# A change to a kernel

A Trainium2 kernel in Tile. Each change is traced through the code before it is run; then its result is given, and at the end why.

## The inputs

From the reference program:

~~~python
D_MODEL = 2048
BATCH = 1
SEQ = 512
DEPTH = 1
DEC_BATCH = 8
DEC_SEQ = 1
PAST_LEN = 256
PAGE_SIZE = 128
M_HEADS = 4
M_DK = 128
M_DV = 256
F_HEADS = 8
F_DH = 128
D_FF = 5632
CONV_W = 3
CHUNK = 128
Q_BLOCK = 128
NORM_EPS = 1e-6
M_QK = M_HEADS * M_DK
M_V = M_HEADS * M_DV
F_W = F_HEADS * F_DH
SPLIT_SIZES = (M_QK, M_QK, M_V, M_V, M_HEADS, M_HEADS, F_W, F_W, F_W, F_HEADS, D_MODEL, D_MODEL)
SPLIT_POINTS = tuple(sum(SPLIT_SIZES[:i + 1]) for i in range(len(SPLIT_SIZES) - 1))
P_IN = sum(SPLIT_SIZES)
IDX_M_FORGET = 5
IDX_F_FORGET = 9
kernel_name = 'hybrid_mlstm_fox_convffn_adaln_step'
~~~

The reference program's inputs, by name, type and shape:

~~~text
x_prompt: float32 [1, 512, 2048]
x_sample: float32 [8, 1, 2048]
c_prompt: float32 [1, 2048]
c_sample: float32 [8, 2048]
cache_k: float32 [1, 20, 128, 8, 128]
cache_v: float32 [1, 20, 128, 8, 128]
cache_logf: float32 [1, 20, 128, 8]
page_table: int32 [8, 2]
state_C: float32 [1, 8, 4, 256, 128]
state_n: float32 [1, 8, 4, 128]
state_m: float32 [1, 8, 4]
state_conv: float32 [1, 8, 2, 5632]
w_ada: float32 [1, 2048, 12288]
b_ada: float32 [1, 12288]
norm1_w: float32 [1, 2048]
w_in: float32 [1, 2048, 10256]
b_in: float32 [1, 10256]
m_hnorm_w: float32 [1, 1024]
f_qnorm_w: float32 [1, 128]
f_knorm_w: float32 [1, 128]
w_proj_a: float32 [1, 1024, 2048]
w_proj_b: float32 [1, 1024, 2048]
w_out: float32 [1, 2048, 2048]
norm2_w: float32 [1, 2048]
w_ffn_in: float32 [1, 2048, 11264]
conv_w: float32 [1, 3, 5632]
conv_b: float32 [1, 5632]
w_ffn_out: float32 [1, 5632, 2048]
~~~

## The kernel

This version passes the check below. Parts that the changes do not touch are left out, as marked.

~~~python
from contextlib import ExitStack
import numpy as np
import concourse.bass as bass
import concourse.tile as tile
from concourse import mybir
from concourse._compat import with_exitstack
from concourse.masks import make_identity
F32 = mybir.dt.float32
F32R = mybir.dt.float32r
BF16 = mybir.dt.bfloat16
I32 = mybir.dt.int32
AF = mybir.ActivationFunctionType
ALU = mybir.AluOpType
AX = mybir.AxisListType
P = 128
DM = 2048
KC = DM // P
SEQ = 512
NS = 8
N = SEQ + NS
HN = N // 2
NB = SEQ // P
MH = 4
FH = 8
DK = 128
DFF = 5632
KF = DFF // P
EPS = 1e-6
# ... lines 29 to 34 left out
C_ADA = 0
# ... lines 36 to 51 left out
def tile_hybrid_step(ctx: ExitStack, tc: tile.TileContext, I, O):
    nc = tc.nc
    S, V, G, T = nc.scalar, nc.vector, nc.gpsimd, nc.tensor
    cp = ctx.enter_context(tc.tile_pool(name="cp", bufs=1))
    cm = tc.alloc_tile_pool(name="cm", bufs=1, side="right")
    wp = ctx.enter_context(tc.tile_pool(name="wp", bufs=2))
    hp = ctx.enter_context(tc.tile_pool(name="hp", bufs=2 * KC))
    sp = ctx.enter_context(tc.tile_pool(name="sp", bufs=33))
    tp = ctx.enter_context(tc.tile_pool(name="tp", bufs=4))
    pa = ctx.enter_context(tc.tile_pool(name="pa", bufs=2, space=bass.MemoryType.PSUM))
    pm = ctx.enter_context(tc.tile_pool(name="pm", bufs=4, space=bass.MemoryType.PSUM))
# ... lines 63 to 69 left out
    def mconst(shape, name, dt=F32):
        return cm.tile(shape, dt, tag=name, name=name)
    def st(name, dt=F32):
        return sp.tile([P, 528], dt, tag="s", name=nm(name))
    def pt(name, dt=F32):
        return sp.tile([P, 528], dt, tag="p", name=nm(name), bufs=8)
# ... lines 76 to 78 left out
        return pm.tile([P, 512], F32, tag="mm", name=nm(name))
    def acc_ps(name):
        return pa.tile([P, 2, 512], F32, tag="acc", name=nm(name))
    def dram(shape, name):
        return dp.tile(shape, F32, tag=nm(name), name=nm(name))
# ... lines 84 to 88 left out
    nc.sync.dma_start(ct, I["cT"])
# ... lines 90 to 94 left out
    for c in range(KC):
        t = st("x")
        nc.sync.dma_start(t[:, :N], I["xT"][:, c, :])
        xs.append(t)
    ident = const([P, P], "ident")
    make_identity(nc, ident)
    identb = mconst([P, P], "identb", BF16)
    V.tensor_copy(identb, ident)
    ones = const([P, P], "ones")
    V.memset(ones, 1.0)
    mask_m = mconst([P, P], "mask_m")
# ... lines 106 to 108 left out
    mask_f = mconst([P, P], "mask_f", BF16)
# ... lines 110 to 117 left out
    S.dma_start(sv, I["small"])
# ... lines 119 to 122 left out
    sel = mconst([P, FH], "sel", F32R)
    V.tensor_tensor(sel, ident[:, :FH], ident[:, 32:32 + FH], op=ALU.add)
    def raw_tile():
        return wp.tile([P, 1024], F32, tag="raw", name=nm("raw"), bufs=8)
    def wraw(src):
        raw = raw_tile()
# ... lines 129 to 133 left out
    def wtwo(tiles, n):
        turn[0] += 1
        wh, wl = ((more[0] if more and turn[0] % 3 == 0 else wp).tile([P, 1024], F32R, tag=t, name=nm(t))
                  for t in ("wh", "wl"))
        m = n // len(tiles)
        for e, t in enumerate(tiles):
            o = slice(e * m, (e + 1) * m)
            S.copy(wh[:, o], t[:, :m])
            V.tensor_tensor(wl[:, o], t[:, :m], wh[:, o].bitcast(F32), op=ALU.subtract)
        return wh, wl
# ... lines 144 to 149 stand in the diff
    def due():
        calls[0] += 1
        if pending and calls[0] % calls[2] < calls[1]:
            pending.pop(0)()
    def step():
        f = bg.pop(0) if bg else None
        if f:
            f()
    def flush():
        while bg:
            step()
    def dense(src, xs, name, raw=None):
        acc = acc_ps(name)
        K = len(xs)
        assert src.shape[1] == K * P
        if slow:
            slow.pop(0)()
        for k0 in range(0, K, 8):
# ... lines 168 to 170 left out
            for k in range(k0, k0 + n):
                xh, xl = xs[k]
                o = slice((k - k0) * P, (k - k0 + 1) * P)
                for i, (a, b) in enumerate(((wh, xh), (wh, xl), (wl, xh))):
# ... lines 175 to 179 left out
    def split(pool, tag, src, name, n=N, eng=V):
        if pool is hp:
            hi = hp.tile([P, 528], F32R, tag="hl", name=nm(name + "h"))
            lo = hp.tile([P, 528], F32R, tag="hl", name=nm(name + "l"))
        else:
            hi, lo = st(name + "h", F32R), st(name + "l", F32R)
        S.copy(hi[:, :n], src[:, :n])
        eng.tensor_tensor(lo[:, :n], src[:, :n], hi[:, :n].bitcast(F32), op=ALU.subtract)
        return hi, lo
    def parts_of(t):
        return t[:, :HN], t[:, HN:2 * HN]
    def three_of(out, w, c0, x, first, last, **kw):
        for i, (a, b) in enumerate(((w[0], x[0]), (w[0], x[1]), (w[1], x[0]))):
            T.matmul(out, a[:, c0:c0 + P], b, start=(first and i == 0), stop=(last and i == 2), **kw)
    ORDER, ORDER1 = (1, 5, 6, 3, 7, 2, 4), (1, 2, 3, 5, 6, 7, 4)
    class Pair:
        def __init__(self, rows, X, order, early):
            self.rows, self.X, self.order, self.early = rows, X, order, early
# ... lines 198 to 216 left out
        def split(self, n):
            src = {1: (0, 0), 2: (0, 1), 4: (1, 1), 5: 1, 6: 2, 3: 4, 7: 3}[n]
            whole = None if isinstance(src, int) or self.early == 1 else self.s[src]
            halves = self.pieces(src)
            self.w[n] = wtwo(halves if whole is None else [whole], 1024)
        def product(self, n):
# ... lines 223 to 226 left out
            for k in range(8):
                three_of(out, self.w[n], k * P, self.X[n][k], first and k == 0, k == 7, skip_group_check=not first)
            del self.w[n]
        def ahead(self, r):
            if self.early == 2:
                for n in {-2: (1,), -1: (2,), 0: (4,), 1: (3,)}.get(r, ()):
                    self.total(n)
            if r + self.early < 7:
                self.split(self.order[r + self.early])
            if self.early == 1:
                for n in ({-1: (1,), 0: (2,), 1: (4,), 2: (3,)} if self.order == ORDER else
                          {-1: (1, 2), 0: (4,), 2: (3,)}).get(r, ()):
                    self.total(n)
        def take(self, n):
            steady = self.order == ORDER
            if n == 1:
                self.tt = self.temp("tt")
                S.copy(self.tt[:, :HN], self.x)
            if n == (5 if steady else 3):
                S.copy(self.tt[:, HN:N], self.y)
            if n == 5 and not steady:
                V.tensor_tensor(self.tt[:, HN:N], self.y, self.tt[:, HN:N], op=ALU.subtract)
            if n == 6:
                self.tg = self.temp("tg")
                S.copy(self.tg[:, :HN], self.x)
# ... lines 252 to 259 left out
    def run_pairs(units, early, late, start=None):
        loads = {2: {1: ((0, 0),), 2: ((1, 0), (1, 1)), 5: ((0, 1),)},
                 1: {1: ((0, 0),), 3: ((1, 0), (1, 1)), 5: ((0, 1),)}}[early]
        for t in range(-early if start is None else start, 7 * len(units) + 5):
            u, r = divmod(t, 7)
            now, nxt = (units[v] if 0 <= v < len(units) else None for v in (u, u + 1))
            if 0 <= u - 1 < len(units):
                units[u - 1].after(r + 7)
# ... lines 268 to 278 left out
            if now:
                now.product(now.order[r])
    eps = const([P, 1], "eps")
    V.memset(eps, EPS)
    def rsqrt(parts, scale, out=None):
# ... lines 284 to 293 stand in the diff
    def squares(tot, src, eng=G):
        if tot is None:
            tot = pt("tot")
            S.activation(tot[:, :N], src, AF.Square)
        else:
            sq = pt("sq")
            S.activation(sq[:, :N], src, AF.Square)
            eng.tensor_tensor(tot[:, :N], tot[:, :N], sq[:, :N], op=ALU.add)
        return tot
    def parts_r(src, eng=G):
        hi, lo = pt("hi", F32R), pt("lo", F32R)
# ... lines 305 to 307 left out
    def sums_r(parts):
        ps = [mm_ps("ms") for _ in range(2)]
        for z in range(2):
            for i, t in enumerate(parts):
                T.matmul(ps[z][:, :HN], onesr, t[:, z * HN:(z + 1) * HN], start=(i == 0), stop=(i == 1))
        return [(ps[z][:, :HN], z * HN, (z + 1) * HN) for z in range(2)]
    def rows_r(src, n):
        t = st("rows", F32R)
        S.mul(t[:, :SEQ], tri[:, :SEQ], 0.0)
        S.copy(t[:n, :SEQ], src)
        V.tensor_tensor(t[32:32 + n, :SEQ], src, t[:n, :SEQ].bitcast(F32), op=ALU.subtract)
        return t
    def spread(rows, i, name):
        ps = mm_ps(name)
        T.matmul(ps, sel[:, i:i + 1].to_broadcast([P, P]), rows[:, :SEQ], start=True, stop=True)
        return ps
    ada = const([P, 96, 9], "ada")
    def ada_mm(ps, steps, pinned):
        for g, (k, w, first, last) in enumerate(steps):
            ins = T.matmul(ps[32 * g:32 * g + 32, :], cs[:, k, :], w, start=first, stop=last, tile_position=(0, 32 * g))
            if pinned and g == 0:
                tc.keep_in_program_order(ins)
    def ada_out(ps, n):
        sb = cm.tile([P, 512], F32, tag="ads", name=nm("ads"))
        tc.keep_in_program_order(S.copy(sb[:, :n * P], ps[:, :n * P]))
        return sb
    def ada_turn(sb, n):
        p2 = mm_ps("adq")
        for j in range(n):
            T.transpose(p2[:, j * P:(j + 1) * P], sb[:, j * P:(j + 1) * P], ident)
        return p2[:, :n * P].rearrange("p (j g i) -> p j g i", j=n, g=4)
    def wide(c, n):
        return sv[:, c:c + n].unsqueeze(2).to_broadcast([P, n, 9])
    def ada_add_one(c0, n, ncol):
        dst = ada[:, c0:c0 + n, :]
        V.tensor_scalar(dst, dst, 1.0, None, op0=ALU.add)
        V.tensor_tensor(dst, dst, wide(ncol, n), op=ALU.mult)
    class First:
# ... lines 346 to 350 left out
        def load(self, end=KC):
            while self.todo:
# ... lines 353 to 358 left out
                self.todo.pop(0)
                self.room[tag] -= 2
                w, m = n * P, 4 // n
                for which in (SC1, SH1):
                    raw = (hp, sp)[tag == "s"].tile([P, 528], F32, tag=tag, name=nm("ar"))
                    r3 = raw[:, :m * w].rearrange("p (k c) -> p k c", k=m)
                    nc.sync.dma_start(r3, I["w_ada"][k0 * P:(k0 + m) * P, which * DM + c0 * P:which * DM + c0 * P + w]
# ... lines 366 to 368 left out
        def part(self, c0, n, s):
            w = n * P
            if s == 0:
                self.ps = mm_ps("adp")
            steps = []
            for which in (SC1, SH1):
                for k in (2 * s, 2 * s + 1):
                    t, tag = self.raws.pop((c0, which, k))
                    if tag:
                        self.room[tag] += 1
                    steps.append((k, t, s == 0, s == KC // 2 - 1))
            ada_mm(self.ps[:, :w], steps, c0 > 0)
        def finish(self, c0, n):
            t = ada_turn(ada_out(self.ps, n), n)
            for i, which in enumerate((SC1, SH1)):
# ... lines 384 to 391 left out
        def steps(self, c0, n):
            return [lambda s=s: self.part(c0, n, s) for s in range(KC // 2)] + [lambda: self.finish(c0, n)]
    def ada_steps(which):
        box = []
        col0 = which * DM
        def part(k):
            if k == 0:
                box.append(mm_ps("adp"))
            raw = [[wraw(I["w_ada"][i * P:(i + 1) * P, col0 + e * 1024:col0 + (e + 1) * 1024]) for e in range(2)]
                   for i in (k, k + 1)]
            for i in (k, k + 1):
                ada_mm(box[0], [(i, raw[i - k][g // 2][:, g % 2 * 512:(g % 2 + 1) * 512], i == 0, i == KC - 1)
                                for g in range(4)], False)
            if k == KC - 2:
                box.append(ada_out(box[0], 4))
        def last():
            t = ada_turn(box[1], 4)
            c0 = which * 16
            dst = ada[:, c0:c0 + 16, :].rearrange("p (g j) i -> p j g i", g=4)
            bias = wide(C_ADA + c0, 16).rearrange("p (g j) i -> p j g i", g=4)
            for j in range(4):
# ... lines 413 to 419 stand in the diff
        V.tensor_scalar(u[:, :SEQ], u[:, :SEQ], ada[:, a, 0:1], ada[:, b, 0:1], op0=ALU.mult, op1=ALU.add)
        V.tensor_tensor(u[:, SEQ:N], u[:, SEQ:N], ada[:, a, 1:9], op=ALU.mult)
        V.tensor_tensor(u[:, SEQ:N], u[:, SEQ:N], ada[:, b, 1:9], op=ALU.add)
        return split(hp, "hl", u, "h", eng=eng)
    def scaled(dst, src, c, sc, halves=(0, 1)):
        a = sc * 16 + c
# ... lines 426 to 435 left out
    def load_group():
        if groups:
            c0, j0, m = groups.pop(0)
            raw = raw_tile()
            nc.sync.dma_start(raw[:, :m * NPH * P].rearrange("p (j c) -> p j c", j=m),
                              I["w_in"][j0:j0 + m, :, c0 * P:(c0 + NPH) * P].rearrange("j p c -> p j c"))
            raws.append(raw)
# ... lines 443 to 457 left out
    def first_chunks(c0, n):
        for c in range(c0, c0 + n):
            h.append(modulate_first(xs[c], c, V))
# ... lines 461 to 464 left out
    for i, (c0, n) in enumerate(phases):
# ... lines 466 to 469 left out
        for j in range(NPRE):
            for _ in range(PRE_STEPS):
                first.load()
                if len(steps) > 1:
                    steps.pop(0)()
# ... lines 475 to 502 left out
    NPG = 2
# ... lines 504 to 511 left out
    V.tensor_scalar(ptf, ptf, float(P), iof, op0=ALU.mult, op1=ALU.add)
    idx_l = mconst([P, NS * NPG], "idx_l", I32)
    V.tensor_copy(idx_l, ptf)
    idx_h = []
    for e in range(2):
        t = mconst([P, NS * NPG], f"idxf{e}")
        V.tensor_scalar(t, ptf, 2.0, float(e), op0=ALU.mult, op1=ALU.add)
# ... lines 519 to 521 left out
    def gather(dst, src, idx):
        return G.indirect_dma_start(dst, None, src, bass.IndirectOffsetOnAxis(ap=idx, axis=0))
# ... lines 524 to 527 left out
    acc, gt, _ = w_in("gates")
    S.activation(z2(gt), acc, AF.Identity, bias=col(C_BG))
# ... lines 530 to 560 left out
        ps = mm_ps("ltp")
# ... lines 562 to 578 left out
        mm, m = cm[cur][:MH, :SEQ], cm[1 - cur][:MH, :SEQ]
# ... lines 580 to 583 left out
        S.activation(m, m, AF.Exp, scale=-1.0)
# ... lines 585 to 589 left out
        ps = mm_ps("aTp")
# ... lines 591 to 595 left out
        V.tensor_tensor(msr, igs, lfm, op=ALU.subtract)
        V.tensor_tensor(msr, msr, m0, op=ALU.max)
        V.tensor_tensor(msr, msr, lfm, op=ALU.add)
# ... lines 599 to 605 left out
        ps = mm_ps("scb")
        for hh in range(MH):
# ... lines 608 to 616 left out
        acc, t, n = w_in("m" + kind)
# ... lines 618 to 623 left out
    class Head:
        pass
    def m_decay(H):
        hh = H.i
# ... lines 628 to 634 left out
        H.we = tiny("we")
        S.activation(H.we[:, :NB], aT[:, :, hh], AF.Exp, bias=nmb[:, SEQ - 1:SEQ])
        H.dts = []
# ... lines 638 to 646 left out
        ps = mm_ps("ST")
# ... lines 648 to 659 left out
        ps = mm_ps("qkt")
# ... lines 661 to 665 left out
        H.pr = tiny("pr")
        V.tensor_tensor(H.pr[:, :NS], H.q[:, SEQ:N], H.k[:, SEQ:N], op=ALU.mult)
        V.tensor_tensor(H.pr[:, NS:2 * NS], H.q[:, SEQ:N], n0[:, H.i], op=ALU.mult)
    def m_dots(H):
        hh = H.i
# ... lines 671 to 673 left out
        H.ssc = ssc = tiny("ssc")
        H.sden = sden = tiny("sden")
# ... lines 676 to 685 left out
    def m_values(H, jj):
        ps = mm_ps("vtp")
# ... lines 688 to 691 left out
        vt = st("vt")
# ... lines 693 to 701 left out
    def m_states(H):
        hh = H.i
        Db, Ib = scb[:, hh, 0], scb[:, hh, 1]
        dv = tiny("dv")
        H.cq = cq = tiny("cq")
# ... lines 707 to 735 left out
        H.rd = rd = st("rd")
# ... lines 737 to 740 left out
        V.tensor_tensor(rd, rd, pse, op=ALU.max)
        V.reciprocal(rd, rd)
    def m_num(H, e):
        psn = mm_ps("num")
        o = slice(e * P, (e + 1) * P)
        for j in range(NB - 1):
            three(psn[:, j * P:], [t[:, o] for t in H.vr[j]], H.dts[j], j == 0, False)
        T.matmul(psn[:, 3 * P:], H.vt[3][:, o], H.dts[3], start=False, stop=True)
        t = st("hm")
        V.tensor_tensor(t[:, :SEQ], psn, H.rd[:, :SEQ], op=ALU.mult)
        H.hm.append(t)
        if e == 1:
            H.dts = H.rd = H.vr = None
    def m_keys(H):
        ps = mm_ps("ktp")
        for j in range(NB):
            T.transpose(ps[:, j * P:(j + 1) * P], H.k[:, j * P:(j + 1) * P], ident)
        H.kt = st("kt")
        V.tensor_tensor(H.kt[:, :SEQ].rearrange("p (j c) -> p j c", j=NB), ps.rearrange("p (j c) -> p j c", j=NB),
                        H.we[:, :NB].unsqueeze(2).to_broadcast([P, NB, P]), op=ALU.mult)
    def m_state(H):
        ps = mm_ps("Cp")
        for j in range(NB):
            T.matmul(ps[:, :257], H.kt[:, j * P:(j + 1) * P], H.vt[j], start=(j == 0), stop=(j == NB - 1))
        cpo = st("cpo")
        S.copy(cpo[:, :257], ps[:, :257])
        G.dma_start(O["Cp"][H.i], cpo[:, :257])
        H.kt = H.vt = None
    def m_tokens(H):
# ... lines 770 to 777 left out
        sq = [pt("sq") for _ in range(2)]
        for e in range(2):
            S.activation(sq[e][:, :N], H.hm[e][:, :N], AF.Square)
        V.tensor_tensor(sq[0][:, :N], sq[0][:, :N], sq[1][:, :N], op=ALU.add)
        H.sq = parts_r(sq[0])
    def m_out(H):
        r = rsqrt(sums_r(H.sq), 1.0 / 256)
        for e in range(2):
            t = H.hm[e]
            V.tensor_tensor(t[:, :N], t[:, :N], r[:, :N], op=ALU.mult)
            V.scalar_tensor_tensor(t[:, :N], t[:, :N], col(C_HN + H.i * 2 + e), H.o[e][:, :N],
                                   op0=ALU.mult, op1=ALU.mult)
            ya.append(split(sp, "s", t, "ya"))
        if H.i == MH - 1:
            G.dma_start(O["ns"], nso)
# ... lines 793 to 800 stand in the diff
        H.q = m_proj("q")
        H.k = m_proj("k")
        bg += [None, on(m_decay, H), on(m_rows, H), None, None, None]
        bg += [on(m_scores, H, j) for j in range(NB)] + [on(m_dots, H)]
        H.v = [m_proj("v"), m_proj("v")]
        bg += [None, on(m_values, H, 0), on(m_values, H, 1), on(m_states, H), None, on(m_den, H), None, on(m_bound, H),
               on(m_keys, H), None, None, None, on(m_num, H, 0), None, on(m_num, H, 1), None, on(m_state, H)]
        H.o = [m_proj("o"), m_proj("o")]
        bg += [None] * 12 + [on(m_tokens, H)] + [None] * 6 + [on(m_out, H)]
    dmg = dram([KC, P, N], "dmg")
    def w_gate(j, which):
        i = 1 + 24 + 24 + which * KC + j
        acc = dense(I["w_in"][i], h, "gate")
        sg = st("sgm")
        S.activation(z2(sg), acc, AF.Sigmoid, bias=col(C_BIN + i - 1))
        return sg
    pending += ada_steps(G1)
    calls[1:] = 1, 2
    sgs = []
    while bg:
        sgs.append(w_gate(len(sgs), 0))
    NG = len(sgs)
# ... lines 823 to 827 left out
    def h_sums(i):
        u = [pt("hu") for _ in range(2)]
# ... lines 830 to 832 left out
        V.tensor_tensor(b11, b11, b12, op=ALU.subtract)
        V.tensor_tensor(b12, b22, b12, op=ALU.subtract)
        V.scalar_tensor_tensor(b22, b22, -1.0, b11, op0=ALU.mult, op1=ALU.subtract)
        V.scalar_tensor_tensor(b21, b22, -1.0, b21, op0=ALU.mult, op1=ALU.subtract)
        for n, f in ((5, b11), (6, b22), (7, b12), (4, b21)):
            t = st("hf", F32R) if n in (5, 6) else pt("hf", F32R)
            hX[n][i] = hi, lo = parts_of(t)
            S.copy(hi, f)
# ... lines 841 to 847 stand in the diff
            super().__init__([I["w_in"][49 + g] for g in gates], hX, order, 1)
        def temp(self, name):
            return pt(name)
        def c11(self):
            V.tensor_tensor(self.tt[:, :HN], self.z, self.tt[:, :HN], op=ALU.add)
        def c12(self):
            V.tensor_tensor(self.tg[:, :HN], self.y, self.tg[:, :HN], op=ALU.add)
        def c22(self):
            V.tensor_tensor(self.tt[:, HN:N], self.x, self.tt[:, HN:N], op=ALU.add)
        def out(self, e):
            g = self.gates[e]
            parts = (self.tt[:, :HN], self.tg[:, :HN]) if e == 0 else (self.tg[:, HN:N], self.tt[:, HN:N])
            for z, t in enumerate(parts):
                o = slice(z * HN, (z + 1) * HN)
                if g < KC:
                    V.tensor_tensor(t, t, self.pa[e][:, o], op=ALU.mult)
                G.dma_start((dmg[g] if g < KC else dsg[g - KC])[:, o], t)
        def after(self, r):
            if r > 10:
                return
            b = [col(C_BIN + 48 + g) for g in self.gates]
            if r == 7:
                S.activation(self.tg[:, HN:N], self.x, AF.Sigmoid, bias=b[1], scale=-1.0)
                self.pa = []
                for g in self.gates:
                    self.pa.append(pt("pao") if g < KC else None)
                    if g < KC:
                        nc.sync.dma_start(self.pa[-1][:, :N], dmg[g])
            if r == 8:
                S.activation(self.tt[:, HN:N], self.tt[:, HN:N], AF.Sigmoid, bias=b[1], scale=-1.0)
                S.activation(self.tt[:, :HN], self.tt[:, :HN], AF.Sigmoid, bias=b[0])
                S.activation(self.tg[:, :HN], self.tg[:, :HN], AF.Sigmoid, bias=b[0])
            if r == 9:
                self.out(1)
            if r == 10:
                self.out(0)
                self.__dict__.clear()
    dv = dram([FH, P, N], "dv")
    class ValuePair(GatePair):
        def __init__(self, heads):
            self.heads = heads
            self.chunks = [25 + 3 * hh + 2 for hh in heads]
            Pair.__init__(self, [I["w_in"][i] for i in self.chunks], hX, ORDER, 1)
        def out(self, e):
            hh = self.heads[e]
            parts = (self.tt[:, :HN], self.tg[:, :HN]) if e == 0 else (self.tg[:, HN:N], self.tt[:, HN:N])
            for z, t in enumerate(parts):
                o = slice(z * HN, (z + 1) * HN)
                G.dma_start(dv[hh][:, o], t)
                G.dma_start(O["vT"][:, hh, o], t)
        def after(self, r):
# ... lines 899 to 901 left out
            if r == 7:
                S.activation(self.tg[:, HN:N], self.x, AF.Identity, bias=b[1], scale=-1.0)
            if r == 8:
                S.activation(self.tt[:, HN:N], self.tt[:, HN:N], AF.Identity, bias=b[1], scale=-1.0)
                S.activation(self.tt[:, :HN], self.tt[:, :HN], AF.Identity, bias=b[0])
                S.activation(self.tg[:, :HN], self.tg[:, :HN], AF.Identity, bias=b[0])
            if r == 9:
                self.out(1)
# ... lines 910 to 917 stand in the diff
        if j == KC - 3:
            early = {c: wraw(I["w_pa"][c]) for c in range(j, KC)}
        if j == KC - 2:
            units[0].load((0, 0), (1, 0))
        if j == KC - 1:
            units[0].load((1, 1), (0, 1))
        acc = dense(I["w_pa"][j], ya, "pa", raw=early.pop(j, None))
        if j == KC - 1:
            with tc.high_priority():
                units[0].split(1)
                units[0].total(1)
                units[0].total(2)
        if j < NG:
            t = sgs[j]
            V.tensor_tensor(z2(t), acc, z2(t), op=ALU.mult)
        else:
            t = pt("pao")
            S.copy(z2(t), acc)
# ... lines 936 to 940 left out
    assert not pending
    ya = sgs = t = None
    T, V, S = (Ordered(tc, e) for e in (T, V, S))
# ... lines 944 to 948 left out
    run_pairs(units, 1, {}, 0)
    hX = units = t = None
    T, V, S = nc.tensor, nc.vector, nc.scalar
# ... lines 952 to 955 left out
    lfd = mconst([FH, NS, FH], "lfd")
    V.tensor_tensor(lfd, lfx.unsqueeze(2).to_broadcast([FH, NS, FH]),
                    ident[:FH, :FH].unsqueeze(1).to_broadcast([FH, NS, FH]), op=ALU.mult)
    lg4 = lfg.rearrange("p (b g) h -> p g b h", g=NPG)
# ... lines 960 to 964 left out
    T.matmul(o0, ones[:FH, :], lfd, start=False, stop=True)
    T.matmul(o1, ups[:, :P], lg4[:, 1], start=True, stop=False)
    T.matmul(o1, ones[:FH, :], lfd, start=False, stop=True)
    sbias = mconst([P, NPG, NS, FH], "sbias")
# ... lines 969 to 976 stand in the diff
        r = rsqrt(sums_r(out.sq), 1.0 / DK)
        V.scalar_tensor_tensor(t[:, :N], t[:, :N], w, r[:, :N], op0=ALU.mult, op1=ALU.mult)
# ... lines 979 to 991 stand in the diff
        S.activation(sq[:, :N], t[:, :N], AF.Square)
        H.sq = parts_r(sq)
    def f_values(H):
        V.tensor_copy(vS[:, :, H.i], H.v[:, SEQ:N])
        ps = mm_ps("vtp")
        for j in range(NB):
            T.transpose(ps[:, j * P:(j + 1) * P], H.v[:, j * P:(j + 1) * P], ident)
        H.vt = split(sp, "s", ps, "fv", 3 * P)
        H.last = st("last")
        S.copy(H.last[:, :P], ps[:, 3 * P:])
    def f_forget(H):
        psb = spread(R["nF"], H.i, "nFb")
        H.nf = st("nfb")
        V.tensor_copy(H.nf[:, :SEQ], psb)
    def f_scores(H, i):
        n = (i + 1) * P
        ps = mm_ps("fS")
        if i == 0:
            T.matmul(ps[:, :n], H.q[:, :n], H.k[:, :n], start=True, stop=False)
        else:
            three(ps[:, :n], [t[:, i * P:n] for t in H.qr], [t[:, :n] for t in H.kr], True, False)
        T.matmul(ps[:, i * P:n], identb, mask_f, start=False, stop=True)
        s = st("fs")
# ... lines 1015 to 1017 left out
        S.activation(s[:, :n], s[:, :n], AF.Exp, bias=sm[:, 0:1], accum_out=sm[:, 1:2])
        V.reciprocal(sm[:, 1:2], sm[:, 1:2])
        V.tensor_scalar(s[:, :n], s[:, :n], sm[:, 1:2], None, op0=ALU.mult)
        H.p.append(s)
        if i == NB - 1:
            H.q = H.k = H.v = H.qr = H.kr = H.nf = None
# ... lines 1024 to 1043 stand in the diff
        H.vt = H.last = H.y = None
    def f_proj(H, i):
        wi[0] = 25 + 3 * H.i + i
# ... lines 1047 to 1115 stand in the diff
        T.matmul(ps[:64, 256:257], pqk, ones[:, 0:1], start=True, stop=True)
        sm = tiny("smx")
        V.tensor_reduce(sm[:64, 0:1], ps[:64, :257], axis=AX.X, op=ALU.max)
        V.tensor_scalar(sm[:64, 0:1], sm[:64, 0:1], -1.0, None, op0=ALU.mult)
        S.activation(pp[:64, :257], ps[:64, :257], AF.Exp, bias=sm[:64, 0:1], accum_out=sm[:64, 1:2])
        V.reciprocal(sm[:64, 1:2], sm[:64, 1:2])
        V.tensor_scalar(pp[:64, :257], pp[:64, :257], sm[:64, 1:2], None, op0=ALU.mult)
    def s_weights():
        ps = mm_ps("sPT")
        for g in range(NPG):
            T.transpose(ps[:, g * 64:(g + 1) * 64], pp[:64, g * P:(g + 1) * P], ident[:64, :64])
        T.matmul(ps[:, 128:192], pp[:64, 256:257].to_broadcast([64, P]), ident[:64, :64], start=True, stop=True)
        V.tensor_tensor(yS, ps[:, 128:192].rearrange("p (b h) -> p b h", b=NS), vS, op=ALU.mult)
        G.memset(pp[:, :512], 0.0)
        pz = pp[:, :512].rearrange("p (g b i) -> p g b i", g=NPG, b=NS)
        V.tensor_copy(pz[:, :, :, :FH], ps[:, :128].rearrange("p (g b h) -> p g b h", g=NPG, b=NS))
        W.pz = pz
# ... lines 1133 to 1139 stand in the diff
        if g == 0:
            W.o = mm_ps("sO")
        for b4 in range(4):
            T.matmul(W.o[32 * b4:32 * b4 + 32, :], W.pz[:, g, n // 4 * 4 + b4, :], W.v.pop(n * 4 + b4)[:, :512],
                     start=(g == 0), stop=(g == NPG - 1), tile_position=(0, 32 * b4))
        if g == 1:
            W.ob = pt("ob")
            S.copy(W.ob[:, :512], W.o)
    def s_heads(i):
        bg4, e = divmod(i, 2)
        ob = W.ob
        ps = mm_ps("sOT")
        for h4 in range(4):
            T.transpose(ps[:, h4 * P:(h4 + 1) * P], ob[:, h4 * P:(h4 + 1) * P], ident)
        for h4 in range(4):
            hh = e * 4 + h4
# ... lines 1156 to 1182 stand in the diff
        V.tensor_tensor(lo[:, SEQ:N], yS[:, :, hh], hi[:, SEQ:N].bitcast(F32), op=ALU.subtract)
    h = None
    mX = {n: [None] * 8 for n in range(1, 8)}
    def hl_parts(pool, tag, src, n=N):
        hi, lo = (pool.tile([P, 528], F32R, tag=tag, name=nm("mf")) for _ in range(2))
        S.copy(hi[:, :n], src[:, :n])
        V.tensor_tensor(lo[:, :n], src[:, :n], hi[:, :n].bitcast(F32), op=ALU.subtract)
        return [(hi[:, o:o + HN], lo[:, o:o + HN]) for o in (0, HN)]
    def m_first(i):
        a = mg[i]
        hi, lo = mX[1][i] = parts_of(st("mf", F32R))
        S.copy(hi, a[:, :HN])
        V.tensor_tensor(lo, a[:, :HN], hi.bitcast(F32), op=ALU.subtract)
    def m_forms(i):
        a, b = mg[i], mg[8 + i]
        mX[2][i], mX[3][i] = hl_parts(hp, "hl", b)
        b11, b12, b21, b22 = (t[:, o:o + HN] for t in (a, b) for o in (0, HN))
        V.tensor_tensor(b11, b11, b12, op=ALU.subtract)
        V.tensor_tensor(b12, b22, b12, op=ALU.subtract)
# ... lines 1202 to 1204 left out
        for n, f in ((6, b22), (4, b21)):
            t = (st if i == 7 else pt)("mf", F32R)
            hi, lo = mX[n][i] = parts_of(t)
            S.copy(hi, f)
# ... lines 1209 to 1211 left out
        mg[i] = mg[8 + i] = None
    dx2, dxa = dram([KC, P, N], "dx2"), dram([KC, P, N], "dxa")
    neg = {}
    class AddPair(Pair):
        def fetch(self, src):
            self.x2 = []
            for e in range(2):
                self.x2.append(self.x2_tile())
# ... lines 1220 to 1250 left out
    class WoPair(AddPair):
# ... lines 1252 to 1257 left out
        def ahead(self, r):
            super().ahead(r)
            if r == 0:
                self.fetch(lambda c: I["xT"][:, c, :])
        def done(self, e):
# ... lines 1263 to 1266 left out
            if tot:
                sq = pt("sq")
                S.activation(sq[:, :N], x2[:, :N], AF.Square)
                G.dma_start(tot[0][:, :N], sq[:, :N], accum_op=ALU.add)
            else:
                tot.append(st("tot"))
                S.activation(tot[0][:, :N], x2[:, :N], AF.Square)
            u = pt("u")
# ... lines 1275 to 1295 left out
    units = [WoPair(c) for c in range(0, KC, 2)]
    order = [j for i in range(8) for j in (i, 8 + i)]
    early = {}
    for n, j in enumerate(order):
        if n == KC - 3:
            early = {c: wraw(I["w_pb"][c]) for c in order[n:]}
        if n == KC - 2:
            assert not pending
            flush()
            b0 = SH2 * 16
            V.tensor_tensor(ada[:, b0:b0 + 16, 1:9], ada[:, b0:b0 + 16, 1:9],
                            ada[:, b0:b0 + 16, 0:1].to_broadcast([P, 16, NS]), op=ALU.subtract)
            dsh = tiny("dsh")
            V.tensor_tensor(dsh[:, :8], ada[:, b0 + 8:b0 + 16, 0], ada[:, b0:b0 + 8, 0], op=ALU.subtract)
            negative(G1)
            cm.release()
            cf = tc.alloc_tile_pool(name="cf", bufs=1, side="right")
# ... lines 1313 to 1318 stand in the diff
        if n == KC - 1:
            more.append(cf)
            turn[0] = 0
            with tc.high_priority():
                units[0].split(1)
                units[0].total(1)
                units[0].total(2)
                turn[0] = 2
                units[0].split(2)
        V.tensor_tensor(z2(mg[j]), acc, z2(mg[j]), op=ALU.mult)
        V.tensor_tensor(mg[j][:, :N], mg[j][:, :N], old[:, :N], op=ALU.add)
# ... lines 1330 to 1336 left out
    def products(out, parts, k0, n, xs, zs, last):
        wh, wl = parts
        for k in range(k0, k0 + n):
            xh, xl = xs[k]
            o = slice((k - k0) * P, (k - k0 + 1) * P)
            for i, (a, b) in enumerate(((wh, xh), (wh, xl), (wl, xh))):
                for z in zs:
                    T.matmul(out[z], a[:, o], b[:, z * HN:(z + 1) * HN], start=(k == 0 and i == 0),
                             stop=(k == last and i == 2))
    raws = {}
    def load2(u, o, e):
        raws[u, o, e] = wraw(I["w_fi"][u + o * KF][:, e * 1024:(e + 1) * 1024])
    def parts2(u, o, e):
        return wtwo([raws.pop((u, o, e))], 1024)
    T, V, S = (Ordered(tc, e) for e in (T, V, S))
    xa, ws = [None] * KC, []
    W2 = units[-1]
# ... lines 1354 to 1362 left out
    def half_squares(z):
        a, b = z * HN, (z + 1) * HN
        if z:
            W2.sq = [pt("sq") for _ in range(2)]
        for e in range(2):
            S.activation(W2.sq[e][:, a:b], W2.x2[e][:, a:b], AF.Square)
    def half_norm(z):
        a, b = z * HN, (z + 1) * HN
        ps = mm_ps("ms")[:, :HN]
        for i, (w, t) in enumerate(((onesr, W2.tot[0]), (onesr, W2.tot[1]), (ones, W2.sq[0]), (ones, W2.sq[1]))):
# ... lines 1373 to 1408 left out
    def new_at():
        at = st("at")
        G.memset(at[:, 0:2], 0.0)
        return at
    X = {n: [None] * 8 for n in range(1, 8)}
# ... lines 1414 to 1431 left out
    acc = [[[t[:, z, :HN] for z in range(2)] for t in (acc_ps("fa"), acc_ps("fg"))]]
    def beside(some, e, z, ks=range(8)):
# ... lines 1434 to 1442 left out
    part = {}
    def whole_conv(f):
        at = new_at()
        for z in range(2):
            S.copy(at[:, 2 + z * HN:2 + (z + 1) * HN], acc[f][0][z])
        acc[f][0] = None
        part[f] = conv_start(f, at)
# ... lines 1450 to 1456 left out
        acc[f] = None
# ... lines 1458 to 1461 left out
        V.tensor_tensor(b11, b11, b12, op=ALU.subtract)
# ... lines 1463 to 1483 left out
    some = [(0, 0, ws[0]), (0, 1, ws[1])]
# ... lines 1485 to 1497 left out
    some = [(0, 0, parts2(0, 0, 1))]
# ... lines 1499 to 1510 left out
    some = None
    for i in range(8):
        X[1][i], X[2][i], X[3][i] = (parts_of(hb[q]) for q in ((i, 0), (8 + i, 0), (8 + i, 1)))
# ... lines 1514 to 1568 left out
    class Whole:
# ... lines 1570 to 1584 left out
        def split(self, c):
            if c < KC:
                self.w[c] = wtwo([self.raw.pop(c)], NR * P)
# ... lines 1588 to 1615 left out
                def f():
                    self.split_features(i)
                    self.split_features(i + 1)
                    for j in (i + 2, i + 3):
                        if j < NR:
                            self.features(j)
                    if i + 2 == NR:
                        self.forms.pop(0)()
                        self.split(0)
                        self.split(1)
                return f
            return {t - 5: a, t - 3: b(0), t - 2: b(2), t - 1: b(4), **{t + c: on(self.turn, c) for c in range(5)}}
    def forms_of(f0):
        fX = {n: [None] * 8 for n in range(1, 8)}
        raw, b4 = {}, []
# ... lines 1631 to 1670 left out
        def last(j):
# ... lines 1672 to 1705 left out
        fX, whole.forms, last = forms_of(f0)
# ... lines 1707 to 1723 left out
            box["ps"] = mm_ps("adp")
# ... lines 1725 to 1728 left out
    def g2_turn():
# ... lines 1730 to 1732 left out
        bias = wide(C_ADA + c0, 16).rearrange("p (g j) i -> p j g i", g=4)
# ... lines 1734 to 1740 left out
    units = [FfnPair(f, ORDER1 if f == 3 else ORDER) for f in range(3, KF)]
# ... lines 1742 to 1749 left out
    X = xa = hb = acc = units = w = None
    units, last = pairs1
    run_pairs(units, 2, {**rest_of(whole[0], units, last), **whole[1].begin(7 * len(units))})
    units, last = pairs2
# ... lines 1754 to 1760 left out
def _pack(inp):
# ... lines 1762 to 1774 left out
    bg = np.zeros((P,), f)
# ... lines 1776 to 1824 left out
def kernel(**inputs):
# ... lines 1826 to 1829 left out
    I = {k: nc.dram_tensor("in_" + k, v.shape, mybir.dt.from_np(v.dtype), kind="ExternalInput").ap()
# ... lines 1831 to 1836 left out
~~~

## The check

Each version is built for the chip and then run in the instruction-level simulator with its race detector on. The run must end, and the outputs must be finite and agree with the reference within bounds. A version can fail by a data race, a semaphore race, a deadlock, NaN or inf, wrong values, a read of memory that it has not written, or a refusal by the build. The simulator fills memory that was never written with NaN and refuses most reads of bytes that still belong to an earlier tile. Tile gives a tile its slot at its first write; tiles of one tag take their slots in the order in which the code first writes them, while other ready work may be reordered; a deadlock over slots is found when the kernel is built.

## Change 1, to the kernel above

~~~diff
--- before.py
+++ after.py
@@ -144,6 +144,8 @@
     def wsplit(src, raw=None):
         with tc.high_priority():
             return wtwo([raw or wraw(src)], src.shape[1])
+    def on(f, *a):
+        return lambda: f(*a)
     pending = []
     calls = [0, 1, 1]
     bg, slow = [], []
@@ -284,10 +286,10 @@
         v, r, t = pt("rv"), out or st("rr"), pt("rt")
         for ps, a, b in parts:
             S.activation(r[:, a:b], ps, AF.Ln, scale=scale, bias=eps)
-            V.tensor_scalar(v[:, a:b], ps, scale, EPS, op0=ALU.mult, op1=ALU.add)
+            S.activation(v[:, a:b], ps, AF.Identity, scale=scale, bias=eps)
         o = slice(parts[0][1], parts[-1][2])
         S.activation(r[:, o], r[:, o], AF.Exp, scale=-0.5)
-        V.tensor_tensor(t[:, o], r[:, o], r[:, o], op=ALU.mult)
+        S.activation(t[:, o], r[:, o], AF.Square)
         V.scalar_tensor_tensor(t[:, o], t[:, o], -0.5, v[:, o], op0=ALU.mult, op1=ALU.mult)
         V.scalar_tensor_tensor(r[:, o], t[:, o], 1.5, r[:, o], op0=ALU.add, op1=ALU.mult)
         return r
@@ -413,7 +415,7 @@
                 V.tensor_tensor(dst[:, j], t[:, j, :, :9], bias[:, j], op=ALU.add)
             if which == SC2:
                 ada_add_one(c0, 16, C_N2)
-        return [lambda k=k: part(k) for k in range(0, KC - 2, 2)] + [lambda: (part(KC - 2), bg.append(last))]
+        return [on(part, k) for k in range(0, KC, 2)] + [last]
     SH1, SC1, G1, SH2, SC2, G2 = range(6)
     def modulate_first(u, c, eng):
         a, b = SC1 * 16 + c, SH1 * 16 + c
@@ -793,8 +795,6 @@
     def three(ps, w, x, first, last):
         for i, (a, b) in enumerate(((w[0], x[0]), (w[0], x[1]), (w[1], x[0]))):
             T.matmul(ps, a, b, start=(first and i == 0), stop=(last and i == 2))
-    def on(f, *a):
-        return lambda: f(*a)
     for hh in range(MH):
         H = Head()
         H.i, H.vt, H.hm, H.v, H.o = hh, [], [], [], []
@@ -841,7 +841,9 @@
             V.tensor_tensor(lo, f, hi.bitcast(F32), op=ALU.subtract)
             if n in (7, 4):
                 G.dma_start(dxf[i + 8 * (n == 4)][:, :N], t[:, :N])
-    dsg = dram([NG, P, N], "dsg")
+    NB2 = 8
+    assert (NG + NB2) % 2 == 0
+    dsg = dram([NB2, P, N], "dsg")
     class GatePair(Pair):
         def __init__(self, gates, order):
             self.gates = gates
@@ -910,8 +912,8 @@
             if r == 10:
                 self.out(0)
                 self.__dict__.clear()
-    gates = list(range(NG, KC + NG))
-    units = [GatePair(gates[2 * i:2 * i + 2], ORDER if i else ORDER1) for i in range(KC // 2)]
+    gates = list(range(NG, KC + NB2))
+    units = [GatePair(gates[2 * i:2 * i + 2], ORDER if i else ORDER1) for i in range(len(gates) // 2)]
     units[2:2] = [ValuePair((2 * i, 2 * i + 1)) for i in range(FH // 2)]
     early = {}
     for j in range(KC):
@@ -969,8 +971,8 @@
     V.tensor_copy(sbias, psb[:, :128].rearrange("p (g b h) -> p g b h", g=NPG, b=NS))
     qwc = mconst([P, 1], "qwc")
     V.tensor_scalar(qwc, col(C_QN), DK ** -0.5, None, op0=ALU.mult)
-    qS = mconst([P, NS, FH], "qS")
-    kS = mconst([P, NS, FH], "kS")
+    qS = mconst([P, 2, NS, 4], "qS")
+    kS = mconst([P, 2, NS, 4], "kS")
     vS = mconst([P, NS, FH], "vS")
     yf = []
     def f_norm(t, w, out):
@@ -979,13 +981,13 @@
     def f_norm_k(H):
         f_norm(H.k, col(C_KN), H)
         G.dma_start(O["kT"][:, H.i, :], H.k[:, :N])
-        V.tensor_copy(kS[:, :, H.i], H.k[:, SEQ:N])
+        V.tensor_copy(kS[:, H.i // 4, :, H.i % 4], H.k[:, SEQ:N])
         H.kr = split(sp, "s", H.k, "fk", SEQ, G)
     def f_norm_q(H):
         if H.i == 0:
             log_exp()
         f_norm(H.q, qwc, H)
-        V.tensor_copy(qS[:, :, H.i], H.q[:, SEQ:N])
+        V.tensor_copy(qS[:, H.i // 4, :, H.i % 4], H.q[:, SEQ:N])
         H.qr = split(sp, "s", H.q, "fq", SEQ, G)
     def f_square(H, t):
         sq = pt("sq")
@@ -1024,20 +1026,19 @@
     def f_turn(H, j):
         w = SEQ - j * P
         ps = mm_ps("fPT")
-        for i in range(j, NB):
-            T.transpose(ps[:, (i - j) * P:(i - j + 1) * P], H.p[i][:, j * P:(j + 1) * P], ident)
-        if j == NB - 1:
-            S.copy(H.last[:, P:2 * P], ps[:, :P])
-            H.p = None
-        else:
-            H.pt.append(split(sp, "s", ps, "fp", w))
+        for b, c in ((j, 0),) if j != 1 else ((1, 0), (3, w)):
+            for i in range(b, NB):
+                T.transpose(ps[:, c + (i - b) * P:c + (i - b + 1) * P], H.p[i][:, b * P:(b + 1) * P], ident)
+        H.pt[j] = split(sp, "s", ps, "fp", w)
+        if j == 1:
+            S.copy(H.last[:, P:2 * P], ps[:, w:w + P])
     def f_attend(H, j):
         if j == 0:
             H.y = mm_ps("fy")
         o = slice(j * P, (j + 1) * P)
         if j < NB - 1:
-            three(H.y[:, j * P:], [t[:, o] for t in H.vt], [t[:, :SEQ - j * P] for t in H.pt[j]], j == 0, False)
-            H.pt[j] = None
+            three(H.y[:, j * P:], [t[:, o] for t in H.vt], [t[:, :SEQ - j * P] for t in H.pt.pop(j)], j == 0, False)
+            H.p = None
             return
         T.matmul(H.y[:, j * P:], H.last[:, :P], H.last[:, P:2 * P], start=False, stop=True)
         yf.append(split(sp, "s", H.y, "yf", SEQ))
@@ -1047,69 +1048,39 @@
         acc, t, n = w_in("fi")
         S.activation(z2(t), acc, AF.Identity, bias=col(C_BIN + n - 1))
         return t
-    pending += ada_steps(SC2)
-    calls[:] = 0, 1, 4
-    def slots(at):
-        bg.extend(at.get(i) for i in range(KC))
-    heads = []
-    for hh in range(FH + 1):
-        if hh < FH:
-            H = Head()
-            H.i, H.p, H.pt = hh, [], []
-            H.v = st("fi")
-            nc.sync.dma_start(H.v[:, :N], dv[hh])
-            heads.append(H)
-        A = heads[hh - 1] if hh > 0 else None
-        first_half, second_half = {}, {}
-        if A:
-            first_half = {4: on(f_norm_k, A), 6: on(f_forget, A), 8: on(f_values, A),
-                          14: on(f_scores, A, 0), 15: on(f_scores, A, 1)}
-            second_half = {0: on(f_scores, A, 2), 2: on(f_scores, A, 3)}
-            second_half.update({7 + j: on(f_turn, A, j) for j in range(NB)})
-            second_half.update({12 + j: on(f_attend, A, j) for j in range(NB)})
-        if hh < FH:
-            second_half[5] = on(f_norm_q, H)
-        slots(first_half)
-        if hh == FH:
-            bg.extend(second_half.get(i) for i in range(KC))
-            break
-        H.q = f_proj(H, 0)
-        f_square(H, H.q)
-        slots(second_half)
-        H.k = f_proj(H, 1)
-        f_square(H, H.k)
-    dqf = dram([NS, FH * P], "dqf")
+    pending += ada_steps(SC2) + ada_steps(SH2)
+    calls[:] = 0, 1, 3
+    dqf = dram([2, NS, 4 * P], "dqf")
     sc = mconst([P, NPG, NS, FH], "sc")
     pp = st("pp")
     yS = mconst([P, NS, FH], "yS")
-    def s_rows():
+    def s_rows(e):
         ps = mm_ps("qSt")
-        T.transpose(ps[:64, :P], qS.rearrange("p b h -> p (b h)"), ident)
+        T.transpose(ps[:32, :P], qS[:, e].rearrange("p b h -> p (b h)"), ident)
         qrow = pt("qrow")
-        V.tensor_copy(qrow[:64, :P], ps[:64, :P])
-        nc.sync.dma_start(dqf.rearrange("b (h d) -> (b h) d", h=FH), qrow[:64, :P])
+        V.tensor_copy(qrow[:32, :P], ps[:32, :P])
+        nc.sync.dma_start(dqf[e].rearrange("b (h d) -> (b h) d", h=4), qrow[:32, :P])
     def s_load(i):
-        b, e = divmod(i, 2)
+        e, b = divmod(i, NS)
         qb = pt("qb")
-        nc.sync.dma_start(qb[:, :512], dqf[b, e * 512:(e + 1) * 512].partition_broadcast(P))
-        W.k[i] = [qb]
+        nc.sync.dma_start(qb[:, :512], dqf[e, b].partition_broadcast(P))
+        kp = raw_tile()
+        W.k[i] = qb, kp
         for g in range(NPG):
-            kp = pt("kp")
-            gather(kp[:, :512], I["cache_k"], idx_h[e][:, b * NPG + g:b * NPG + g + 1])
-            W.k[i].append(kp)
+            gather(kp[:, g * 512:(g + 1) * 512], I["cache_k"], idx_h[e][:, b * NPG + g:b * NPG + g + 1])
     def s_scores(i):
-        b, e = divmod(i, 2)
-        qb, *kps = W.k.pop(i)
+        e, b = divmod(i, NS)
+        qb, kp = W.k.pop(i)
         v = Ordered(tc, nc.vector)
-        for g, kp in enumerate(kps):
-            v.tensor_tensor(kp[:, :512], kp[:, :512], qb[:, :512], op=ALU.mult)
-            v.tensor_reduce(sc[:, g, b, e * 4:e * 4 + 4], kp[:, :512].rearrange("p (h d) -> p h d", h=4),
-                            axis=AX.X, op=ALU.add)
+        k2 = kp.rearrange("p (g c) -> p g c", g=NPG)
+        v.tensor_tensor(k2, k2, qb[:, :512].unsqueeze(1).to_broadcast([P, NPG, 512]), op=ALU.mult)
+        v.tensor_reduce(sc[:, :, b, e * 4:e * 4 + 4], kp.rearrange("p (g h d) -> p g h d", g=NPG, h=4),
+                        axis=AX.X, op=ALU.add)
     def s_bias():
         V.tensor_tensor(sc, sc, sbias, op=ALU.add)
     def s_softmax():
         pqk = pt("pqk")[:, :64]
-        V.tensor_tensor(pqk, qS.rearrange("p b h -> p (b h)"), kS.rearrange("p b h -> p (b h)"), op=ALU.mult)
+        V.tensor_tensor(pqk.rearrange("p (b e h) -> p e b h", b=NS, e=2), qS, kS, op=ALU.mult)
         ps = mm_ps("sS")
         for g in range(NPG):
             T.transpose(ps[:64, g * P:(g + 1) * P], sc[:, g].rearrange("p b h -> p (b h)"), ident)
@@ -1133,7 +1104,7 @@
     W = Head()
     def s_gather(i):
         e, g, b = i // 8 % 2, i // 4 % 2, i // 16 * 4 + i % 4
-        W.v[i] = pt("vp")
+        W.v[i] = (pt if i // 4 % 2 else st)("vp")
         gather(W.v[i][:, :512], I["cache_v"], idx_h[e][:, b * NPG + g:b * NPG + g + 1])
     def s_attend(n):
         g = n % 2
@@ -1156,27 +1127,73 @@
             V.tensor_tensor(yS[:, bg4 * 4:bg4 * 4 + 4, hh], yS[:, bg4 * 4:bg4 * 4 + 4, hh],
                             ps[:, h4 * P:(h4 + 1) * P].rearrange("p (b i) -> p b i", b=4)[:, :, hh], op=ALU.add)
     W.v, W.k = {}, {}
-    bg += [s_rows] + [None] * 12 + [on(s_load, 0), None, None, on(s_load, 1)] + [None] * 5
-    for i in range(NS * 2):
-        bg += [on(s_scores, i), None] + ([on(s_load, i + 2)] if i + 2 < NS * 2 else []) + [None] * 2
-    bg += [s_bias, None, s_softmax] + [None] * 6 + [s_weights] + [None] * 4
-    bg += [on(s_gather, i) for i in range(6)] + [None] * 4
+    plan = {}
+    def at(chunk, k, f, *a):
+        plan.setdefault(chunk * KC + k, []).append(on(f, *a))
+    heads = []
+    for hh in range(FH):
+        H = Head()
+        H.i, H.p, H.pt = hh, [], {}
+        heads.append(H)
+        c = 2 * hh
+        at(c + 1, 5, f_norm_q, H)
+        at(c + 2, 4, f_norm_k, H)
+        at(c + 2, 6, f_forget, H)
+        at(c + 2, 8, f_values, H)
+        at(c + 2, 14, f_scores, H, 0)
+        at(c + 2, 14, f_scores, H, 1)
+        at(c + 3, 0, f_scores, H, 2)
+        at(c + 3, 2, f_scores, H, 3)
+        for k, j in ((7, 0), (8, 1), (9, 2)):
+            at(c + 3, k, f_turn, H, j)
+        for j in range(NB):
+            at(c + 3, 12 + j, f_attend, H, j)
+    for e, c in enumerate((7, 15)):
+        at(c, 11, s_rows, e)
+        for i in range(1 + e):
+            at(c + 1, i, s_load, e * 8 + i)
+    for i in range(8):
+        at(8 + i, 11 if i % 2 == 0 else 4, s_scores, i)
+        if i < 7:
+            at(8 + i, 12 if i % 2 == 0 else 6, s_load, i + 1)
+        at(16, 9 + 5 * i, s_scores, 8 + i)
+        if i < 6:
+            at(16, 11 + 5 * i, s_load, 10 + i)
+    for i in range(8):
+        at(18, 8 + i, s_gather, i)
+    at(19, 0, s_bias)
+    at(19, 2, s_softmax)
+    at(19, 9, s_weights)
     for n in range(8):
-        bg += [on(s_attend, n)] + [on(s_gather, i) for i in range(n * 4 + 6, min(n * 4 + 10, 32))]
-        bg += [on(s_heads, n // 2)] if n % 2 else [None]
-        bg += [None] * 3
-    mg = []
-    for j in range(KC):
-        if j == 0:
-            assert not pending
-            pending += ada_steps(SH2)
-            calls[:] = 0, 1, 4
-        if j < NG:
-            mg.append(st("sgm"))
-            nc.sync.dma_start(mg[j][:, :N], dsg[j])
-        else:
-            mg.append(w_gate(j, 1))
+        at(19, 13 + 7 * n, s_attend, n)
+        for i in range(n * 4 + 8, min(n * 4 + 12, 32)):
+            at(19, 13 + 7 * n + 1 + i % 4, s_gather, i)
+        if n % 2:
+            at(19, 13 + 7 * n + 3, s_heads, n // 2)
+    def run(fs):
+        for f in fs:
+            f()
+    assert not bg
+    bg += [on(run, plan[i]) if i in plan else None for i in range(max(plan) + 1)]
+    for H in heads:
+        H.q = f_proj(H, 0)
+        f_square(H, H.q)
+        H.v = st("fi")
+        nc.sync.dma_start(H.v[:, :N], dv[H.i])
+        H.k = f_proj(H, 1)
+        f_square(H, H.k)
+    H = None
+    mg = [None] * KC
+    calls[:] = 0, 1, 4
+    def fetch_gate(j):
+        mg[j] = st("sgm")
+        nc.sync.dma_start(mg[j][:, :N], dsg[j])
+    for j in range(NB2, KC):
+        mg[j] = w_gate(j, 1)
     flush()
+    fetch_gate(0)
+    fetch_gate(1)
+    calls[:] = 0, 1, 2
     for hh in range(FH):
         hi, lo = yf[hh]
         S.copy(hi[:, SEQ:N], yS[:, :, hh])
@@ -1313,6 +1330,8 @@
             units[0].load((0, 0), (0, 1))
         if n == KC - 1:
             units[0].load((1, 0), (1, 1))
+        if n % 2 == 0 and n // 2 + 2 < NB2:
+            fetch_gate(n // 2 + 2)
         old = pt("mgo")
         nc.sync.dma_start(old[:, :N], dmg[j])
         acc = dense(I["w_pb"][j], yf, "pb", raw=early.pop(j, None))
~~~

### Trace

1. Hunks in order.
 - `on` moves up beside `wsplit`.
 - `rsqrt`: `v` (Identity) and `t` (Square) move from Vector to Scalar.
 - `ada_steps`: returns eight parts plus `last`, all for `pending`.
 - The old `on` is deleted.
 - `dsg` becomes `[NB2, P, N]` with NB2 = 8, under an assert on NG's parity.
 - `gates` runs to KC + NB2, so there are more `GatePair` units.
 - `qS`, `kS` become `[P, 2, NS, 4]`; `f_norm_k`, `f_norm_q` index them so.
 - `f_turn`/`f_attend`: `H.pt` is a dict, and block 3 is turned within j = 1.
 - Fox schedule: an explicit `plan`; `dqf` is `[2, NS, 512]`; `kp` comes from tag `raw`.
 - `s_gather` alternates tags `s` and `p`; `mg` is filled by `w_gate` for 8..15 and by `fetch_gate` for 0..7.
 - The `w_pb` loop fetches gates two ahead.

2. `on` is needed by `ada_steps`, the head loop and the plan. It now stands at function level ahead of `pending`, so every printed call finds it bound.

3. `rsqrt`: `S.activation(v[:, a:b], ps, AF.Identity, scale=scale, bias=eps)` gives scale·x + eps, the former value. `eps` is memset before the definition and already served the Ln call on the same partitions. The Trainium skill's ScalarE page lets that engine read PSUM, and lists identity and square with a 1-ULP budget. The Newton correction therefore keeps its inputs to rounding.

4. Pending counts. How often `due()` runs lies in left-out lines. The old code popped 8 SC2 entries within 16 projections at 1 in 4 and then asserted `not pending`, which needs 32 calls, two per `dense`.
 - G1 now has 9 entries. At 1 in 2 over NG + 16 dense calls, up to 18 or so pops are available before `assert not pending`, if the period stands.
 - SC2 + SH2 have 18. Sixteen projections give 32 calls at 1 in 3, so 10 pops; eight gates give 16 calls at 1 in 4, so 4; four remain. `calls[:] = 0, 1, 2` gives one pop per `w_pb` chunk, so n = 0..3 finish them.
 The assert at n = KC - 2 holds. Does SH2's first part start before SC2's `ads` tile is free? SC2's `last` is popped first, and it reads that tile by `ada_turn`; the single slot then frees.

5. NG's parity. The old `slots` extends KC = 16 entries per projection, so one dense takes 16 steps. The last M head leaves `[None] * 12`, tokens, six `None` and `m_out`: 20 entries. In that last head the batches of 11 and 17 drain in the 32 steps after each. The loop `while bg` then runs gate 0 (16) and gate 1 (4): NG = 2. Could moving `last` out of `bg` alter that? Two gates pop only about two G1 parts, so the old `last` was not appended there either. 2 + 8 is even.

6. Gates are 2..23, 22 of them, 11 units plus four value pairs. The pairing 14,15 / 16,17 keeps each pair on one side of KC. `dsg[g - KC]` spans 0..7. The weights are `I["w_in"][49 + g]`, at most 72; `w_gate(8, 1)` uses 1 + 48 + 16 + 8 = 73. Each index is covered once. `run_pairs` bounds itself by `len(units)`.

7. `qS` layout. `at(c, 11, s_rows, e)` with c = 7: head 3's `f_norm_q` is at (7, 5). With c = 15: head 7's is at (15, 5). Each half is complete before its transpose. `qS[:, e]` flattens to 32 contiguous columns, giving `ps[:32, :P]`. Row b·4 + h lands at `dqf[e]` offset b·512 + h·128. In `s_softmax`, `pqk.rearrange("p (b e h) -> p e b h", ...)` puts a product at b·8 + e·4 + h, the order of `sc[:, g]` flattened. The two agree.

8. Page scores. Load 0 is at (8,0), score 0 at (8,11); load 1 (8,12), score 1 (9,4); load 4 (11,6), score 4 (12,11); load 7 (14,12), score 7 (15,4). For e = 1: loads 8 and 9 at (16,0), (16,1); score 8 at 9, load 10 at 11, score 9 at 14; score 15 at chunk 18, step 12, before `s_bias` at (19,0). Every `W.k.pop` follows its load. `kp` receives both 512-column halves, and the reduce of `[P,2,4,128]` matches `sc[:, :, b, e*4:e*4+4]`, all fp32.

9. Does holding `kp` in `raw` (8 slots) jam? In code order at most two `kp` are live, an ada part holds four and a weight load one or two: at most 8. Each `kp` is freed by scores that need only earlier code, so no cycle appears.

10. `f_turn` at j = 1: w = 384; block 1 takes columns 0..383 (i = 1, 2, 3), block 3 takes 384..511 (i = 3), one bank of 512. The split covers 384, and `H.last[:, P:2 * P]` copies 384..511. j = 2 covers 256. `f_attend` 0, 1, 2 pop keys 0, 1, 2; j = 3 reads `H.last`, written at step 8 and read at step 15. `H.p` is dropped at step 12, after the last turn at 9. These transposes do not accumulate, so sharing the bank loses nothing.

11. Tag `s` (33 slots) at chunk 17, step 2: `yf` of seven heads 14, `mg[8]` 1, and head 7's qr, kr, nf, vt, last, p = 12: total 27. `pp` takes its slot only at `s_softmax`. At chunk 22: `yf` 16, gates 8..13 6, `pp` 1, value pages 4: 27. After `flush()`, `yf` 16 plus `mg[8]` to `mg[15]` and the fetched gates 0 and 1 make 26.

12. Tag `p` (8 slots): during heads, two `qb`, two square parts and `rsqrt`'s `rv` and `rt` make about six; later, four odd value pages, `ob` and `pqk` make six. `s_gather` groups of four alternate tags, and group n + 2 is gathered after `s_attend(n)` pops group n. PSUM `mm` (4): `adp`, then `fy` or `sO`, leaves two to turn over.

13. Softmax (19,2), weights (19,9), attend 0 (19,13), attend 7 at step 19·16 + 62, heads at 65: index 369 of 384, done inside 24 chunks. All `yS` additions precede the copies into `yf` after `flush()`.

14. `mg`. The order is 0, 8, 1, 9...; gates 0 and 1 are fetched first, and n = 0 fetches 2, needed at n = 4; n = 10 fetches 7, needed at n = 14. `dsg` was written through tracked DRAM tiles by `run_pairs` long before. Nothing is read unwritten.

15. Weighing. No certain fault emerged. The riskiest new access is the half-written `qS` read by `s_rows(0)`, closed by `f_norm_q` of head 3 at (7, 5) before (7, 11). Residual risk lies in unseen lines: the step rate within `dense`, whether `assert not bg` meets leftovers, and the full `raw` count of step 9. The forecast is a pass.

Verdict before the run: it passes the check (chance of passing: 80 in 100).

### Result

The version passed the check. It also gave the right result on a Trainium2 chip.

## Why change 1 passed

A near version deadlocked:

~~~text
DeadlockException: Deadlock detected!
Tile lo1814_12373 (needed by I-12375, InstTensorTensor from kernel.py::308) is waiting for a slot of tag 'p' of pool 'sp' (bufs=8); all of that tag's slots are held by hi1813_12372, kp1763_12099, kp1764_12103, kp1794_12259, kp1795_12263, qb1762_12097, qb1793_12257, sq1812_12370.
Tile vtp1835_12488 (needed by I-12489, InstMatmult from kernel.py::1000) is waiting for a slot of tag 'mm' of pool 'pm' (bufs=4); all of that tag's slots are held by adp1491_10542, ms1823_12429, ms1824_12430, nFb1830_12465.
[cut]
~~~

From that version to this one:

~~~diff
--- before.py
+++ after.py
@@ -1065,17 +1065,16 @@
         qb = pt("qb")
         nc.sync.dma_start(qb[:, :512], dqf[e, b].partition_broadcast(P))
-        W.k[i] = [qb]
+        kp = raw_tile()
+        W.k[i] = qb, kp
         for g in range(NPG):
-            kp = pt("kp")
-            gather(kp[:, :512], I["cache_k"], idx_h[e][:, b * NPG + g:b * NPG + g + 1])
-            W.k[i].append(kp)
+            gather(kp[:, g * 512:(g + 1) * 512], I["cache_k"], idx_h[e][:, b * NPG + g:b * NPG + g + 1])
     def s_scores(i):
         e, b = divmod(i, NS)
-        qb, *kps = W.k.pop(i)
+        qb, kp = W.k.pop(i)
         v = Ordered(tc, nc.vector)
-        for g, kp in enumerate(kps):
-            v.tensor_tensor(kp[:, :512], kp[:, :512], qb[:, :512], op=ALU.mult)
-            v.tensor_reduce(sc[:, g, b, e * 4:e * 4 + 4], kp[:, :512].rearrange("p (h d) -> p h d", h=4),
-                            axis=AX.X, op=ALU.add)
+        k2 = kp.rearrange("p (g c) -> p g c", g=NPG)
+        v.tensor_tensor(k2, k2, qb[:, :512].unsqueeze(1).to_broadcast([P, NPG, 512]), op=ALU.mult)
+        v.tensor_reduce(sc[:, :, b, e * 4:e * 4 + 4], kp.rearrange("p (g h d) -> p g h d", g=NPG, h=4),
+                        axis=AX.X, op=ALU.add)
     def s_bias():
         V.tensor_tensor(sc, sc, sbias, op=ALU.add)
@@ -1152,10 +1151,10 @@
     for e, c in enumerate((7, 15)):
         at(c, 11, s_rows, e)
-        for i in range(2):
+        for i in range(1 + e):
             at(c + 1, i, s_load, e * 8 + i)
     for i in range(8):
         at(8 + i, 11 if i % 2 == 0 else 4, s_scores, i)
-        if i < 6:
-            at(8 + i, 12 if i % 2 == 0 else 6, s_load, i + 2)
+        if i < 7:
+            at(8 + i, 12 if i % 2 == 0 else 6, s_load, i + 1)
         at(16, 9 + 5 * i, s_scores, 8 + i)
         if i < 6:
~~~

The place that broke in the near version is tag `p` of pool `sp`, 8 slots. In the near version each page load took three of them: `qb` and, for each of two `g`, `kp = pt("kp")`. With two loads outstanding that is six, and the message lists exactly six: two `qb`, four `kp`. The other two holders are `sq1812` and `hi1813`; `lo1814`, the second half made by `parts_r`, found no slot. `hi` and `sq` cannot be freed until `lo` is written, and the pages wait for scores issued later, which `Ordered(tc, nc.vector)` keeps behind earlier Vector work. The second line, `vtp1835` waiting for `mm`, is likely a consequence: two `ms` tiles wait for the `rsqrt` behind the same blocked work.

In the passing version `kp = raw_tile()` puts both 512-column halves in one 1024-column `raw` tile, so a load takes one `p` slot. During the heads, `at(8 + i, 12 if i % 2 == 0 else 6, s_load, i + 1)` also follows the score of page i, leaving one load outstanding there. Two remain outstanding only in the e = 1 part, at two `p` slots. The rule, that a tag's live tiles may not exceed its `bufs` while their release depends on work that is itself held behind the write waiting for a slot, comes from the message and the stated slot behaviour.

The trace in hindsight. Steps 8, 9 and 12 decided it: loads precede scores, and `kp` is off tag `p`. Step 12 names the right tag, but its "make about six" is an estimate. Step 6 is true: its 22 gates, "at most 72" and the pairing 14,15 / 16,17 recount correctly. Step 4 goes wrong where it carries two calls per `dense` over to `w_pa` and `w_pb`: `ya` and `yf` have eight entries, so `for k0 in range(0, K, 8)` runs once for each of those chunks. If `due()` runs once per such block, as 32 calls in 16 projections suggest, G1 gets about 10 pops for its 9 entries, not 18, and the last four entries are popped by n = 7, not n = 3. Both are still in time, so its conclusion stands. Steps 4, 5 and 9 rested on left-out lines: the calls of `due()`, the steps within `dense`, and the weight loads' hold on `raw`. The result settles that no deadlock comes from `raw` and that `assert not bg` and the `assert not pending` lines hold; the chip run separately gave the right result.

To carry over. When a schedule lets loads run ahead of their use, count per tag every tile held between load and use, plus the temporaries of work issued in between, against that tag's `bufs`.
